# A change to a kernel

A Trainium2 kernel in raw Bass. Each change is traced through the code before it is run; then its result is given, and at the end why.

## The inputs

From the reference program:

~~~python
D_MODEL = 1024
BATCH = 1
SEQ = 1024
DEPTH = 1
CHUNK = 64
Q_BLOCK = 128
MLA_HEADS = 8
QK_NOPE_DIM = 64
QK_ROPE_DIM = 32
QK_HEAD_DIM = QK_NOPE_DIM + QK_ROPE_DIM
V_HEAD_DIM = 64
Q_LORA_RANK = 256
KV_LORA_RANK = 128
ROPE_THETA = 10000.0
CONV_WIDTH = D_MODEL // 2
CONV_KERNEL = 31
N_BRANCHES = 2
N_GROUPS = 4
EXPERTS_PER_GROUP = 8
N_EXPERTS = N_GROUPS * EXPERTS_PER_GROUP
TOP_K_IN_GROUP = 2
EXPERT_FF = 256
EPS = 1e-6
IN_SIZES = (Q_LORA_RANK, KV_LORA_RANK, QK_ROPE_DIM, 2 * CONV_WIDTH, N_BRANCHES * D_MODEL)
IN_COLS = sum(IN_SIZES)
IN_SPLITS = tuple(int(v) for v in np.cumsum(IN_SIZES)[:-1])
kernel_name = "hybrid_mla_conformer_hiermoe_block"
~~~

The reference program's inputs, by name, type and shape:

~~~text
x: float32 [1, 1024, 1024]
positions: int32 [1, 1024]
g_mix: float32 [1, 1024]
w_in: float32 [1, 1024, 3488]
g_q_lora: float32 [1, 256]
w_uq: float32 [1, 256, 768]
g_kv_lora: float32 [1, 128]
w_ukv: float32 [1, 128, 1024]
g_qk_q: float32 [1, 96]
g_qk_k: float32 [1, 96]
w_o_mla: float32 [1, 512, 1024]
w_dw: float32 [1, 31, 512]
b_dw: float32 [1, 512]
g_conv_ln: float32 [1, 512]
b_conv_ln: float32 [1, 512]
w_conv_out: float32 [1, 512, 1024]
b_gates: float32 [1, 2048]
w_out: float32 [1, 1024, 1024]
g_ffn: float32 [1, 1024]
w_group_router: float32 [1, 1024, 4]
b_group_router: float32 [1, 4]
w_expert_router: float32 [1, 1024, 32]
b_expert_router: float32 [1, 32]
w_e_gate: float32 [1, 32, 1024, 256]
w_e_up: float32 [1, 32, 1024, 256]
w_e_down: float32 [1, 32, 256, 1024]
~~~

## The kernel

This version passes the check below. Parts that the changes do not touch are left out, as marked.

~~~python
import concourse.bass as bass
from concourse import mybir
from contextlib import ExitStack
F32 = mybir.dt.float32
F32R = mybir.dt.float32r
BF16 = mybir.dt.bfloat16
I32 = mybir.dt.int32
U32 = mybir.dt.uint32
ALU = mybir.AluOpType
ACT = mybir.ActivationFunctionType
AX = mybir.AxisListType
P = 128
D = 1024
T = 1024
NTILE = T // P
KD = D // P
HEADS, NOPE, ROPE, VD = 8, 64, 32, 64
QK = NOPE + ROPE
HALF = ROPE // 2
QL, KVL = 256, 128
DOWN = QL + KVL + ROPE
CW = 512
NC = CW // P
TAPS = 31
PAD = TAPS - 1
NG, EPG, FF = 4, 8, 256
NE = NG * EPG
EPS = 1e-6
CHUNK = 64
MASKED = -1e30
THETA = 10000.0
MAXB = 2 * T // P + NE
SLOTS = 4
NBT = MAXB + SLOTS
GLU_UNITS = 2 * NC
GATE_UNITS = 2 * D // P
IN_UNITS = GLU_UNITS + GATE_UNITS
OUT_UNITS = D // P
TAPS_PER_UNIT = 7
LN_UNIT = 20
def build(nc, x, positions, g_mix, w_in, g_q_lora, w_uq, g_kv_lora, w_ukv, g_qk_q, g_qk_k,
# ... lines 42 to 44 left out
    K = 1024
    base = (nc.sbuf_base + 127) // 128 * 128
    at = {"top": base}
    def place(name, shape, dt, offset):
        return nc.alloc_sbuf_tensor_at(name, shape, dt, offset=offset)
    def room(nbytes):
        o = at["top"]
        at["top"] += (nbytes + 31) // 32 * 32
        assert at["top"] <= nc.sbuf_usable_end, at["top"]
        return o
    def small(name, shape, dt=F32):
        n = 2 if dt == BF16 else 4
        for s in shape[1:]:
            n *= s
        return place(name, shape, dt, room(n))
    R1 = room(64 * K)
    R2 = room(64 * K)
    R3 = room(32 * K)
    R6 = room(24 * K)
# ... lines 64 to 75 left out
    UW = T + PAD
    up = [place(f"up{c}", [P, UW], F32, o) for c, o in enumerate((R3 + 16 * K, R3 + 20 * K + 256, R2 + 48 * K, R2 + 56 * K))]
    sg = place("sg", [P, T], F32, R3 + 25 * K)
    QTO = room(8 * K)
    qT = place("qT", [P, 2, HEADS * P], F32, QTO)
    attnT = place("attnT", [P, 4, T], F32, R3 + 16 * K)
    kT = place("kT", [P, HEADS, T], F32, R1)
    vv = place("vv", [P, NTILE, HEADS * VD], F32, R1 + 32 * K)
    pr = place("pr", [P, 2, T], F32, R1 + 48 * K)
    pT = place("pT", [P, 2, T], F32, R1 + 56 * K)
    wuq = place("wuq", [P, 2, HEADS * QK], F32, R6)
    wukv = place("wukv", [P, HEADS * (NOPE + VD)], F32, R6 + 8 * K)
    qn = place("qn", [P, HEADS, QK], F32, R6 + 12 * K)
    kn = place("kn", [P, HEADS, QK], F32, R6 + 15 * K)
    sq2 = place("sq2", [P, HEADS, QK], F32, R6 + 18 * K)
    tmpr = place("tmpr", [P, HEADS, ROPE], F32, R6 + 21 * K)
# ... lines 92 to 104 left out
    WO = (R2, R2 + 24 * K, R1 + 32 * K, R6)
# ... lines 106 to 113 left out
    On = small("On", [P, HEADS * VD])
    QDO = room(NTILE * DOWN * 4)
    qd = place("qd", [P, NTILE, DOWN], F32, QDO)
    wout_hi = [place(f"wout_hi{k}", [P, D], F32R, o) for k, o in enumerate(
        (R6 + 8 * K, R6 + 16 * K, R6 + 12 * K, R6 + 20 * K, QTO, QTO + 4 * K, QDO, QDO + 4 * K))]
    ident = small("ident", [P, P])
    mean_w = small("mean_w", [P, P])
    mrow = small("mrow", [1, 2, P], BF16)
    before = small("before", [P, P], BF16)
    ones_b = small("ones_b", [P, P], BF16)
    one_row = small("one_row", [1, P])
    vecs = place("vecs", [48, P], F32, R6 + 14 * K)
    V_GM, V_BG, V_BD, V_GL, V_BL, V_GQ, V_GK, V_NQ, V_NK = 0, 8, 24, 28, 32, 36, 38, 39, 40
    NV = 41
# ... lines 128 to 131 left out
    posf = place("posf", [NTILE, P], F32, R6 + 15 * K + 512)
    posc = small("posc", [P, NTILE])
    gqk = small("gqk", [P, 2, QK])
    invf = small("invf", [P, HALF])
    ang = place("ang", [P, NTILE, HALF], F32, R2 + 36 * K)
    turns = place("turns", [P, NTILE, HALF], F32, R2 + 36 * K + 512)
    sincos = small("sincos", [P, 2, NTILE, HALF])
    krr = small("krr", [P, NTILE, ROPE])
    krt = place("krt", [P, NTILE, ROPE], F32, R3 + 29 * K)
    rtab = small("rtab", [P, 2, NTILE, ROPE])
    ss1 = small("ss1", [P, NTILE])
    rs1 = small("rs1", [P, NTILE])
    ss3 = small("ss3", [P, 3, NTILE])
# ... lines 145 to 150 left out
    lg = place("lg", [P, NTILE, NG], F32, R6 + 3 * K)
    le = place("le", [P, NTILE, NE], F32, R6 + 4 * K)
    pen = place("pen", [P, NTILE, NG], F32, R6 + 5 * K)
    tg = place("tg", [P, NTILE, NG], F32, R6 + 5 * K + 512)
    oh = [place(f"oh{i}", [P, NTILE, NE], F32, R3 + 12 * K + i * K) for i in range(2)]
    te = place("te", [P, NTILE, NE], F32, R3 + 14 * K)
    ab = small("ab", [P, NTILE, NE], BF16)
    s8 = [small(f"s8_{i}", [P, NTILE]) for i in range(6)]
    wt = small("wt", [P, 2, NTILE])
    pre = place("pre", [P, NTILE + 1, NE], F32, R3 + 17 * K)
    nb = small("nb", [P, NE])
    incl = small("incl", [P, NE])
    b128 = small("b128", [P, NE])
# ... lines 164 to 189 left out
    swt = small("swt", [P, NBT])
    wcol = [small(f"wcol{i}", [P, 1]) for i in range(2)]
    icol = [small(f"icol{i}", [P, 1], I32) for i in range(2)]
    rcol = [small(f"rcol{i}", [P, 1], I32) for i in range(2)]
    eps = small("eps", [P, 1])
    mhalf = small("mhalf", [P, 2, HEADS])
    tick_a, tick_d, tick_p = [small(f"tick_{e}", [1, 2]) for e in "adp"]
    h2_d = nc.dram_tensor("h2_rows", (T, D), F32, kind="Internal").ap()
    first_d = nc.dram_tensor("first", (2, P), F32, kind="Internal").ap()
    pb = nc.alloc_psum_tensor("pb", [P, 8, 512], F32)
    def banks(a, n):
        return pb[:, a:a + n, :].rearrange("p b f -> p (b f)")
    ctx = ExitStack()
    with ctx:
        ctx.enter_context(nc.allow_non_contiguous_dma(reason="small per-channel vectors"))
        def sem(name):
            return ctx.enter_context(nc.semaphore(name))
        x_in = [sem(f"x_in{j}") for j in range(NTILE)]
        small_in = sem("small_in")
# ... lines 209 to 220 left out
        u_hi, u_lo, u_mm, u_ev = [sem(n) for n in ("unit_hi", "unit_lo", "unit_mm", "unit_ev")]
# ... lines 222 to 225 left out
        ln_mu, ln_d, ln_sq, ln_var, ln_sd, ln_y, ln_u = [sem(n) for n in ("ln_mu", "ln_d", "ln_sq", "ln_var", "ln_sd", "ln_y", "ln_u")]
        m_full, m_free = sem("misc_full"), sem("misc_free")
        qk_raw, qk_sq, qk_ok, qT_ok = [sem(n) for n in ("qk_raw", "qk_sq", "qk_ok", "qT_ok")]
        sc_ok, mx_ok, ex_ok, pt_ok, pt_a, pt_d, pv_ok = [sem(n) for n in
            ("scores", "row_max", "probs", "probs_T_ps", "probs_T_a", "probs_T_d", "pv")]
        on_ok = sem("attn_norm")
        sp_hi, sp_lo = sem("branch_hi"), sem("branch_lo")
        yab, yab_used, mg_ok = sem("branches_ps"), sem("branches_used"), sem("merged")
        mg_hi_ok, mg_lo_ok, wo_hi_ok, wo_lo_ok = [sem(n) for n in ("merged_hi", "merged_lo", "wout_hi_ok", "wout_lo_ok")]
        x1_ps, x1_ok, ss7, rs7, h2_ok, h2t_ps, h2t_ok, lg_ps, lg_ok = [sem(n) for n in
            ("x1_ps", "x1_ok", "ss7", "rs7", "h2_ok", "h2T_ps", "h2T_ok", "logits_ps", "logits_ok")]
        r_in, r_exp, a_ok, rc_ps, route_ok = [sem(n) for n in ("r_in", "r_exp", "assign", "rank_ps", "route_ok")]
        ohpb_ok, slot_ps, iota_ok = [sem(n) for n in ("slot_factors", "slot_ps", "iota_ok")]
# ... lines 239 to 253 left out
        def unit_col(u):
            if u < GLU_UNITS:
                return DOWN + (CW if u % 2 == 0 else 0) + (u // 2) * P
            return DOWN + 2 * CW + (u - GLU_UNITS) * P
        PREP = ["qdT", "q0", "q1", "kv0", "kv1", "qT0", "qT1", "kT0", "kT1"]
        GU_BANK = (2, 6)
        WOUT_ORDER = (4, 5, 6, 7, 0, 1, 2, 3)
        EARLY = ((NTILE - 1) * HEADS + 4, (NTILE - 1) * HEADS + 5)
        def slots(j, h, part):
            got = [("oT", j - 1)] if (h, part) == (2, 1) and j else []
            nxt = {(0, 0): "qdT", (0, 1): "q0", (1, 0): "q1", (1, 1): "kv0", (2, 0): "kv1",
                   (4, 1): "qT0", (5, 0): "qT1", (5, 1): "kT0", (6, 0): "kT1"}
            return got + ([(nxt[h, part], j + 1)] if j + 1 < NTILE and (h, part) in nxt else [])
        order = [(k, 0) for k in PREP]
# ... lines 268 to 274 left out
        def _(sp):
# ... lines 276 to 290 left out
            for u in range(IN_UNITS):
# ... lines 292 to 294 left out
                sp.dma_start(ws_raw[:, u % 2, :, :], win_v[:, :, unit_col(u):unit_col(u) + P]).then_inc(ws_in[u % 2], 16)
            sp.wait_ge(u_hi, IN_UNITS)
            sp.wait_ge(u_lo, IN_UNITS)
            sp.dma_start(wuq[:, :, :], w_uq[0].rearrange("(k p) c -> p k c", p=P)).then_inc(uq_in, 16)
            sp.wait_ge(u_mm, IN_UNITS - 1)
            sp.dma_start(wukv[:, :], w_ukv[0]).then_inc(uq_in, 16)
            sp.wait_ge(m_full, at_stage["kT1", NTILE - 1] + 1)
            for c in range(OUT_UNITS):
                u = IN_UNITS + c
                if c >= 2:
                    sp.wait_ge(u_hi, u - 1)
                    sp.wait_ge(u_lo, u - 1)
                sp.dma_start(ws_raw[:, u % 2, 0:4, :], wo_v[:, :, c * P:(c + 1) * P]).then_inc(ws_in[u % 2], 16)
                sp.dma_start(ws_raw[:, u % 2, 4:8, :], wco_v[:, :, c * P:(c + 1) * P]).then_inc(ws_in[u % 2], 16)
                if c == 1:
                    sp.wait_ge(sp_hi, 4)
                    sp.wait_ge(sp_lo, 4)
                    sp.dma_start(wout[:, :, :], w_out[0].rearrange("(k p) c -> p k c", p=P)).then_inc(wout_in, 16)
            sp.wait_ge(u_mm, IN_UNITS + OUT_UNITS)
            sp.dma_start(wr[:, :, 0:NG], w_group_router[0].rearrange("(k p) c -> p k c", p=P)).then_inc(gff_in, 16)
            sp.dma_start(wr[:, :, NG:NG + NE], w_expert_router[0].rearrange("(k p) c -> p k c", p=P)).then_inc(gff_in, 16)
# ... lines 316 to 329 left out
            def load_expert(b, e, used):
                if used is not None:
                    sp.wait_ge(gu_ps, used)
                sp.dma_start(wgu[b][:, :, 0:FF], w_e_gate[0][bass.ds(e, 1), :, :].rearrange("e (k p) f -> p (e k) f", p=P)).then_inc(w_in0[b], 16)
                sp.dma_start(wgu[b][:, :, FF:2 * FF], w_e_up[0][bass.ds(e, 1), :, :].rearrange("e (k p) f -> p (e k) f", p=P)).then_inc(w_in0[b], 16)
                if used is not None:
                    sp.wait_ge(y_ps, used)
                sp.dma_start(wed[b][:, :, :], w_e_down[0][bass.ds(e, 1), :, :].rearrange("e (k p) f -> p (e k) f", p=P)).then_inc(w_in1[b], 16)
# ... lines 338 to 353 left out
        def _(pool):
            g = nc.gpsimd
            n = [0]
            def link(ins):
                n[0] += 1
                ins.then_inc(pch, 1)
                pool.wait_ge(pch, n[0])
            link(g.memset(ident[:, :], 0.0))
            g.affine_select(out=ident[:, :], in_=ident[:, :], compare_op=ALU.not_equal, fill=1.0, base=0,
                            pattern=[[-1, P]], channel_multiplier=1).then_inc(ident_ok, 1)
            g.memset(mean_w[:, :], 1.0 / CW)
            g.memset(tick_a[:, :], 0.0)
            g.memset(eps[:, :], EPS)
            g.memset(mhalf[:, :, :], -0.5)
            g.memset(tick_p[:, :], 0.0)
            for f in range(HALF):
                g.memset(invf[:, f:f + 1], float(THETA ** (-f / HALF)))
            g.memset(ones_b[:, :], 1.0)
            g.memset(one32[:, :], 1.0)
            g.memset(one_row[:, :], 1.0)
            link(g.memset(before[:, :], 0.0))
# ... lines 375 to 382 left out
            g.iota(io8[:, :], pattern=[[P, 8]], base=0, channel_multiplier=0, allow_small_or_imprecise_dtypes=True)
            g.iota(io4[:, :], pattern=[[SLOTS, MAXB // SLOTS]], base=0, channel_multiplier=0, allow_small_or_imprecise_dtypes=True).then_inc(consts, 1)
            def rstd(dst, src, count, power):
                link(g.tensor_scalar(dst, src, 1.0 / count, EPS, ALU.mult, ALU.add))
                return g.tensor_tensor(dst, dst, power, ALU.pow)
# ... lines 388 to 412 left out
            g.iota(iop[:, :], pattern=[[1, P]], base=0, channel_multiplier=0, allow_small_or_imprecise_dtypes=True)
            g.iota(iob[:, :], pattern=[[1, NBT]], base=0, channel_multiplier=0, allow_small_or_imprecise_dtypes=True).then_inc(iota_ok, 1)
            pool.wait_ge(a_ok, 1)
            for b in range(2):
                g.memset(hg[b][:, :], 0.0).then_inc(hg_zero, 1)
            for b in range(2):
                pool.dma_start(first_d[b:b + 1, :].rearrange("a p -> p a"), ident[:, 0:1]).then_inc(y_out[b], 16)
            for i in range(2):
                pool.wait_ge(h2_out[i], 16 * NTILE // 2)
            pool.wait_ge(route_ok, 1)
            ntrip = pool.value_load(ntrip_i[0:1, 0:1], min_val=2, max_val=MAXB // SLOTS)
            def gather(b, count):
                pool.wait_ge(ic_ok, count)
                pool.sem_inc(pch, 1)
                g.indirect_dma_start(out=hg[b][:, :], out_offset=None, in_=h2_d,
                                     in_offset=bass.IndirectOffsetOnAxis(ap=icol[b][:, 0:1].bitcast(U32), axis=0),
                                     bounds_check=T - 1, oob_is_err=False).then_inc(hg_in[b], 16)
            def scatter(b, count, before):
                pool.wait_ge(y_a, count + 1)
                pool.sem_inc(pch, 1)
                pool.wait_ge(y_d_ok, count + 1)
                pool.sem_inc(pch, 1)
                pool.wait_ge(y_out[1 - b], before)
                pool.sem_inc(pch, 1)
                g.indirect_dma_start(out=out[0], out_offset=bass.IndirectOffsetOnAxis(ap=rcol[b][:, 0:1].bitcast(U32), axis=0),
                                     in_=yb[b][:, :], in_offset=None, compute_op=ALU.add,
                                     bounds_check=T - 1, oob_is_err=False).then_inc(y_out[b], 16)
# ... lines 440 to 452 left out
        def _(act):
# ... lines 454 to 458 left out
            def sumsq(j):
                act.wait_ge(x_in[j], 16)
                if j:
                    act.wait_ge(s_ss, j)
                a.activation(sqj[:, :], xs[:, j, :], ACT.Square, accum_out=ss1[:, j:j + 1]).then_inc(s_ss, 1)
            def down_out(j):
                act.wait_ge(dn_ps, j + 1)
                a.activation(qd[:, j, :], pb[:, 6 + j % 2, 0:DOWN], ACT.Copy).then_inc(dn_ev, 1)
                act.wait_ge(dn_ev, j + 1)
                if j:
                    act.wait_ge(ss3_ok, j)
                for s, (lo, hi) in enumerate(((0, QL), (QL, QL + KVL), (QL + KVL, DOWN))):
                    i = a.activation(sq3[:, lo:hi], qd[:, j, lo:hi], ACT.Square, accum_out=ss3[:, s, j:j + 1])
                i.then_inc(ss3_ok, 1)
# ... lines 473 to 485 left out
            def unit_hi(u):
                act.wait_ge(ws_in[u % 2], 16 * (u // 2 + 1) if u < IN_UNITS else 16 * (IN_UNITS // 2) + 32 * ((u - IN_UNITS) // 2 + 1))
                if u >= 2:
                    act.wait_ge(u_mm, u - 1)
                a.activation(ws[0][:, u % 2, :, :], ws_raw[:, u % 2, :, :], ACT.Copy).then_inc(u_hi, 1)
            unit_hi(0)
            unit_hi(1)
            for u in range(IN_UNITS):
# ... lines 494 to 509 left out
                if u == 1:
                    act.wait_ge(sin_in, 1)
                    a.activation(sincos[:, :, :, :], sincos[:, :, :, :], ACT.Sin).then_inc(sin_ok, 1)
                if u == LN_UNIT:
                    for c in range(NC):
                        act.wait_ge(ln_d, c + 1)
                        a.activation(lnt[c][:, :], cv[:, c, :], ACT.Square).then_inc(ln_sq, 1)
                if u == LN_UNIT + 1:
                    act.wait_ge(ln_var, 1)
                    a.activation(lnr[:, :], banks(6, 2), ACT.Sqrt, bias=eps[:, :]).then_inc(ln_sd, 1)
                if u == LN_UNIT + 2:
                    for c in range(NC):
# ... lines 522 to 524 left out
            def misc(kind, t):
                s = at_stage[kind, t]
                M = pb[:, 7, :]
                if kind in ("q0", "q1"):
                    act.wait_ge(m_full, s + 1)
                    h = 4 * (kind == "q1")
                    a.activation(qn[:, h:h + 4, :], M[:, 0:4 * QK].rearrange("p (h c) -> p h c", h=4), ACT.Copy).then_inc(m_free, 1)
                    if kind == "q1":
                        act.wait_ge(m_free, s + 1)
                        if t:
                            act.wait_ge(head_ss, 2 * t)
                        a.activation(sq2[:, :, :], qn[:, :, :], ACT.Square).then_inc(qk_sq, 1)
                if kind in ("kv0", "kv1"):
                    act.wait_ge(m_full, s + 1)
                    h = 4 * (kind == "kv1")
                    kv = M.rearrange("p (h c) -> p h c", h=4)
                    a.activation(kn[:, h:h + 4, 0:NOPE], kv[:, :, 0:NOPE], ACT.Copy)
                    a.activation(vv[:, t, h * VD:(h + 4) * VD].rearrange("p (h c) -> p h c", h=4), kv[:, :, NOPE:], ACT.Copy).then_inc(m_free, 1)
                    if kind == "kv1":
                        act.wait_ge(m_free, s + 1)
                        act.wait_ge(head_ss, 2 * t + 1)
                        a.activation(sq2[:, :, 0:NOPE], kn[:, :, 0:NOPE], ACT.Square).then_inc(qk_sq, 1)
                if kind in ("qT0", "qT1"):
                    act.wait_ge(m_full, s + 1)
                    h = 4 * (kind == "qT1")
                    a.activation(qT[0:QK, t % 2, h * P:(h + 4) * P], M[0:QK, :], ACT.Copy, scale=vcol[0:QK, V_NQ:V_NQ + 1]).then_inc(m_free, 1)
                if kind == "oT":
                    act.wait_ge(m_full, s + 1)
                    a.activation(attnT[:, :, t * P:(t + 1) * P], M.rearrange("p (c t) -> p c t", c=4), ACT.Copy).then_inc(m_free, 1)
            def exps(n):
                j, h = divmod(n, HEADS)
                w = (j + 1) * P
                act.wait_ge(mx_ok, n + 1)
                if n >= 2:
                    act.wait_ge(pt_ok, n - 1)
                a.activation(pr[:, n % 2, 0:w], banks(2 * (n % 2), 2)[:, 0:w], ACT.Exp,
                             bias=nmax[:, n % 2:n % 2 + 1], accum_out=rsum[:, j % 2, h:h + 1]).then_inc(ex_ok, 1)
            for k in PREP:
                misc(k, 0)
            exps(0)
            exps(1)
            for n in range(NTILE * HEADS):
                j, h = divmod(n, HEADS)
                if j >= 4:
                    act.wait_ge(pt_ok, n + 1)
                    act.wait_ge(pv_ok, n - 1)
                    a.activation(pT[:, n % 2, 512:(j + 1) * P], banks(5, 1)[:, 0:(j + 1) * P - 512], ACT.Copy).then_inc(pt_a, 1)
                for k, t in slots(j, h, 0):
                    misc(k, t)
                if n + 2 < NTILE * HEADS:
                    exps(n + 2)
                for k, t in slots(j, h, 1):
                    misc(k, t)
                if n in EARLY:
                    unit_hi(IN_UNITS + EARLY.index(n))
            misc("oT", NTILE - 1)
            for c in range(2):
                a.activation(aT[0][:, 4 + 2 * c:6 + 2 * c, :], cv[:, 2 * c:2 * c + 2, :], ACT.Copy).then_inc(sp_hi, 1)
            act.wait_ge(m_free, len(order))
            for c in range(2):
                a.activation(aT[0][:, 2 * c:2 * c + 2, :], attnT[:, 2 * c:2 * c + 2, :], ACT.Copy).then_inc(sp_hi, 1)
            def wout_half(k):
                if k in (0, 2):
                    act.wait_ge(u_mm, IN_UNITS + OUT_UNITS - 1 + k // 2)
                a.activation(wout_hi[k][:, :], wout[:, k, :], ACT.Copy).then_inc(wo_hi_ok, 1)
            for c in range(OUT_UNITS):
                if c + 2 < OUT_UNITS:
# ... lines 592 to 599 left out
                act.wait_ge(mg_ok, c + 1)
                a.activation(mg[0][:, c, :], gates[:, c, :], ACT.Copy).then_inc(mg_hi_ok, 1)
            wout_half(2)
            wout_half(3)
            def half_two(j):
                act.wait_ge(h2t_ps, j + 1)
                if j >= 2:
                    act.wait_ge(lg_ps, j - 1)
                a.activation(h2T[:, j % 2, :, :], banks(4, 2).rearrange("p (k t) -> p k t", k=KD), ACT.Copy).then_inc(h2t_ok, 1)
            for j in range(NTILE):
                act.wait_ge(x1_ok, j + 1)
# ... lines 611 to 624 left out
            with act.Fori(0, ntrip) as i:
                for q in range(SLOTS):
# ... lines 627 to 630 left out
                    act.wait_ge(wc_ok, nth)
                    a.activation(yb[q % 2][:, 0:512], pb[:, 4, :], ACT.Copy, scale=wcol[q % 2][:, :]).then_inc(y_a, 1)
        @block.vector
        def _(dve):
            v = nc.vector
            n = [0]
            def link(ins):
                n[0] += 1
                ins.then_inc(dch, 1)
                dve.wait_ge(dch, n[0])
            def diagonal(j):
                dve.wait_ge(s_rs, j + 1)
                v.tensor_scalar(diag[:, j % 2, :], ident[:, :], rs1[:, j:j + 1], None, ALU.mult).then_inc(s_xn, 1)
            dve.wait_ge(ident_ok, 1)
            diagonal(0)
            dve.wait_ge(consts, 1)
            dve.wait_ge(small_in, 16 * 13)
            link(v.tensor_copy(posf[:, :], posi[:, :]))
            v.tensor_copy(posf[:, :], posf[:, :]).then_inc(vec_c, 1)
            dve.wait_ge(vec_t, 1)
            v.tensor_copy(vcol[:, 0:NV], pb[:, 6, 0:NV])
# ... lines 652 to 655 left out
            def lo_half(j):
                dve.wait_ge(s_hi, j + 1)
                v.tensor_tensor(hT[1][:, :, j * P:(j + 1) * P], hp[:, j % 2, :, :],
                                hT[0][:, :, j * P:(j + 1) * P].bitcast(F32), ALU.subtract).then_inc(s_lo, 1)
            diagonal(1)
            for j in range(NTILE):
# ... lines 662 to 669 left out
                if j == 0:
                    dve.wait_ge(dn_hi, 1)
                    v.tensor_tensor(wdn[1][:, :, :], wdn_raw[:, :, :], wdn[0][:, :, :].bitcast(F32), ALU.subtract).then_inc(dn_lo, 1)
                lo_half(j)
            def unit_lo(u):
                dve.wait_ge(u_hi, u + 1)
                if u >= 2:
                    dve.wait_ge(u_mm, u - 1)
                v.tensor_tensor(ws[1][:, u % 2, :, :], ws_raw[:, u % 2, :, :], ws[0][:, u % 2, :, :].bitcast(F32), ALU.subtract).then_inc(u_lo, 1)
            def tap(k):
                c, t = divmod(k, TAPS)
                w = dwc[:, t * NC + c:t * NC + c + 1]
                src = up[c][:, t:t + T]
                if t == 0:
                    link(v.tensor_scalar(cv[:, c, :], src, w, vcol[:, V_BD + c:V_BD + c + 1], ALU.mult, ALU.add))
                else:
                    i = v.scalar_tensor_tensor(out=cv[:, c, :], in0=src, scalar=w, in1=cv[:, c, :], op0=ALU.mult, op1=ALU.add)
                    if t < TAPS - 1:
                        link(i)
                    else:
                        i.then_inc(conv_done, 1)
            def rotary_angles():
# ... lines 692 to 695 left out
                TWO_PI = 6.283185307179586
# ... lines 697 to 704 left out
                PI = 3.1415925
# ... lines 706 to 713 left out
                def gain(w, half):
                    return gqk[:, w, NOPE + half * HALF:NOPE + (half + 1) * HALF].unsqueeze(1).broadcast_to([P, NTILE, HALF])
# ... lines 716 to 729 left out
            for u in range(IN_UNITS):
# ... lines 731 to 734 left out
                if u < GLU_UNITS and u % 2 == 1:
                    dve.wait_ge(u_mm, u + 1)
                    dve.wait_ge(u_ev, u)
                    v.memset(up[u // 2][:, 0:PAD], 0.0)
                    v.tensor_tensor(up[u // 2][:, PAD:UW], banks(2 * (u % 2) + 2, 2), sg[:, :], ALU.mult).then_inc(u_ev, 1)
                    dve.wait_ge(u_ev, u + 1)
                if u + 2 < IN_UNITS:
# ... lines 742 to 752 left out
                if u == LN_UNIT:
                    dve.wait_ge(ln_mu, 1)
                    for c in range(NC):
                        v.tensor_tensor(cv[:, c, :], cv[:, c, :], banks(0, 2), ALU.subtract).then_inc(ln_d, 1)
                if u == LN_UNIT + 1:
                    dve.wait_ge(ln_sd, 1)
# ... lines 759 to 763 left out
            def misc(kind, t):
                s = at_stage[kind, t]
                M = pb[:, 7, :]
                if kind == "qdT":
                    dve.wait_ge(m_full, s + 1)
                    v.tensor_tensor(qdT[:, :, :], M[:, 0:3 * P].rearrange("p (c t) -> p c t", c=3),
                                    vcol[:, V_GQ:V_GQ + 3].unsqueeze(2).broadcast_to([P, 3, P]), ALU.mult).then_inc(m_free, 1)
                if kind == "q1":
                    dve.wait_ge(qk_sq, 2 * t + 1)
                    v.reduce_sum(ssh[:, 0, :], sq2[:, :, :], axis=AX.X).then_inc(head_ss, 1)
                if kind == "kv1":
                    dve.wait_ge(qk_sq, 2 * t + 2)
                    link(v.reduce_sum(ssh[:, 1, :], sq2[:, :, 0:NOPE], axis=AX.X))
                    v.tensor_scalar(ssh[:, 1, :], ssh[:, 1, :], ss3[:, 2, t:t + 1], None, ALU.add).then_inc(head_ss, 1)
                if kind in ("kT0", "kT1"):
                    dve.wait_ge(m_full, s + 1)
                    h = 4 * (kind == "kT1")
                    v.tensor_scalar(kT[0:QK, h:h + 4, t * P:(t + 1) * P], M[0:QK, :].rearrange("p (h t) -> p h t", h=4),
                                    vcol[0:QK, V_NK:V_NK + 1], None, ALU.mult).then_inc(m_free, 1)
            def rowmax(n):
                j, h = divmod(n, HEADS)
                dve.wait_ge(sc_ok, n + 1)
                if n >= 2:
                    dve.wait_ge(ex_ok, n - 1)
                v.tensor_reduce(out=nmax[:, n % 2:n % 2 + 1], in_=banks(2 * (n % 2), 2)[:, 0:(j + 1) * P],
                                axis=AX.X, op=ALU.max, negate=True).then_inc(mx_ok, 1)
            for k in PREP:
                misc(k, 0)
            rowmax(0)
            rowmax(1)
            for m in range(NTILE * HEADS):
                j, h = divmod(m, HEADS)
                dve.wait_ge(pt_ok, m + 1)
                if m >= 2:
                    dve.wait_ge(pv_ok, m - 1)
                v.tensor_copy(pT[:, m % 2, 0:min(512, (j + 1) * P)], banks(4, 1)[:, 0:min(512, (j + 1) * P)]).then_inc(pt_d, 1)
                for k, t in slots(j, h, 0):
                    misc(k, t)
                if m + 2 < NTILE * HEADS:
                    rowmax(m + 2)
                for k, t in slots(j, h, 1):
                    misc(k, t)
                if m in EARLY:
                    unit_lo(IN_UNITS + EARLY.index(m))
                if h + 1 == HEADS:
                    dve.wait_ge(ex_ok, m + 1)
                    link(v.reciprocal(rinv[:, :], rsum[:, j % 2, :]))
                    dve.wait_ge(pv_ok, m + 1)
                    if j:
                        dve.wait_ge(m_free, at_stage["oT", j - 1] + 1)
                    v.tensor_tensor(On[:, :].rearrange("p (h c) -> p h c", h=HEADS), pb[:, 6, :].rearrange("p (h c) -> p h c", h=HEADS),
                                    rinv[:, :].unsqueeze(2).broadcast_to([P, HEADS, VD]), ALU.mult).then_inc(on_ok, 1)
            for c in range(2):
                dve.wait_ge(sp_hi, c + 1)
                v.tensor_tensor(aT[1][:, 4 + 2 * c:6 + 2 * c, :], cv[:, 2 * c:2 * c + 2, :], aT[0][:, 4 + 2 * c:6 + 2 * c, :].bitcast(F32), ALU.subtract).then_inc(sp_lo, 1)
            for c in range(2):
                dve.wait_ge(sp_hi, c + 3)
                v.tensor_tensor(aT[1][:, 2 * c:2 * c + 2, :], attnT[:, 2 * c:2 * c + 2, :], aT[0][:, 2 * c:2 * c + 2, :].bitcast(F32), ALU.subtract).then_inc(sp_lo, 1)
            def wout_rest(k, count):
                dve.wait_ge(wo_hi_ok, count)
                v.tensor_tensor(wout_lo[:, k, :], wout[:, k, :], wout_hi[k][:, :].bitcast(F32), ALU.subtract).then_inc(wo_lo_ok, 1)
            def merged_lo(c):
                dve.wait_ge(mg_hi_ok, c + 1)
                v.tensor_tensor(mg[1][:, c, :], gates[:, c, :], mg[0][:, c, :].bitcast(F32), ALU.subtract).then_inc(mg_lo_ok, 1)
            for c in range(OUT_UNITS):
                dve.wait_ge(u_mm, IN_UNITS + c + 1)
                v.tensor_tensor(gates[:, c, :], gates[:, c, :], banks(4 * (c % 2), 2), ALU.mult)
                v.tensor_tensor(gates[:, KD + c, :], gates[:, KD + c, :], banks(4 * (c % 2) + 2, 2), ALU.mult).then_inc(yab_used, 1)
                dve.wait_ge(yab_used, c + 1)
                v.tensor_tensor(gates[:, c, :], gates[:, c, :], gates[:, KD + c, :], ALU.add).then_inc(mg_ok, 1)
# ... lines 834 to 843 left out
            def logits_out(j):
                dve.wait_ge(lg_ps, j + 1)
                v.tensor_copy(lg[:, j, :], pb[:, 6, 0:NG])
                v.tensor_copy(le[:, j, :], pb[:, 6, NG:NG + NE]).then_inc(lg_ok, 1)
            dve.wait_ge(gff_in, 16 * 5)
            for j in range(NTILE):
                dve.wait_ge(x1_ps, j + 1)
                dve.wait_ge(xb_in[j % 2], 16 * (j // 2 + 1))
                v.tensor_tensor(x1[:, j, :], xb[:, j % 2, :], banks(2 * (j % 2), 2), ALU.add).then_inc(x1_ok, 1)
                dve.wait_ge(ss7, j + 1)
                dve.wait_ge(rs7, j + 1)
# ... lines 855 to 863 left out
            def bc(t, n):
                return t.unsqueeze(2).broadcast_to([P, NTILE, n])
            def row(t, n):
                return t.unsqueeze(1).broadcast_to([P, NTILE, n])
# ... lines 868 to 896 left out
            def block_experts(lo, hi):
                n = hi - lo
                link(v.tensor_tensor(cmpb[:, lo:hi, :], incl[0:1, :].unsqueeze(1).broadcast_to([1, n, NE]), iob[0:1, lo:hi].unsqueeze(2).broadcast_to([1, n, NE]), ALU.is_le))
                link(v.reduce_sum(bexp_f[:, lo:hi], cmpb[:, lo:hi, :], axis=AX.X))
                return v.tensor_scalar(bexp[:, lo:hi], bexp_f[:, lo:hi], float(NE - 1), None, ALU.min)
# ... lines 902 to 919 left out
            def flat(t):
                return t.rearrange("p c j -> p (c j)").unsqueeze(2)
            def count(t, n):
                return t.unsqueeze(1).broadcast_to([P, 2 * NTILE, n])
# ... lines 924 to 944 left out
            def gathered_T(b, count, col):
                dve.wait_ge(hgt_ps, count)
                v.tensor_copy(hgT[b][:, :, :], banks(0, 2).rearrange("p (k t) -> p k t", k=KD)).then_inc(hgt_ok, 1)
                v.tensor_scalar(icol[b][:, :], stok[:, bass.ds(col, 1)], 0.0, None, ALU.add).then_inc(ic_ok, 1)
# ... lines 949 to 965 left out
        def _(pe):
            t_ = nc.tensor
            def three(out, w, m, start, stop):
                t_.matmul(out, w(0), m(0), start=start, stop=False)
                t_.matmul(out, w(0), m(1), start=False, stop=False)
                return t_.matmul(out, w(1), m(0), start=False, stop=stop)
# ... lines 972 to 978 left out
            def scaled_T(j):
                pe.wait_ge(s_xn, j + 1)
                pe.wait_ge(x_in[j], 16)
                if j >= 2:
                    pe.wait_ge(s_hp, j - 1)
                for k in range(KD):
                    i = t_.matmul(banks(2 * (j % 2), 2)[:, k * P:(k + 1) * P], xs[:, j, k * P:(k + 1) * P], diag[:, j % 2, :], start=True, stop=True)
                i.then_inc(s_xt, 1)
# ... lines 987 to 1020 left out
            def misc(kind, t):
                s = at_stage[kind, t]
                M = pb[:, 7, :]
                if s:
                    pe.wait_ge(m_free, s)
                if kind == "qdT":
                    pe.wait_ge(qd_ok, 1)
                    for c in range(3):
                        i = t_.transpose(M[:, c * P:(c + 1) * P], qd[:, t, c * P:(c + 1) * P], ident[:, :])
                if kind in ("q0", "q1"):
                    pe.wait_ge(uq_in, 32)
                    c0 = 4 * QK * (kind == "q1")
                    for k in range(2):
                        i = t_.matmul(M[:, 0:4 * QK], qdT[:, k, :], wuq[:, k, c0:c0 + 4 * QK], start=(k == 0), stop=(k == 1))
                if kind in ("kv0", "kv1"):
                    c0 = 512 * (kind == "kv1")
                    i = t_.matmul(M, qdT[:, 2, :], wukv[:, c0:c0 + 512], start=True, stop=True)
                if kind in ("qT0", "qT1", "kT0", "kT1"):
                    src = qn if kind[0] == "q" else kn
                    pe.wait_ge(qk_ok, 2 * t + (1 if kind[0] == "q" else 2))
                    h0 = 4 * (kind[2] == "1")
                    for h in range(4):
                        i = t_.transpose(M[0:QK, h * P:(h + 1) * P], src[:, h0 + h, :], ident[:, :])
                if kind == "oT":
                    pe.wait_ge(on_ok, t + 1)
                    for c in range(4):
                        i = t_.transpose(M[:, c * P:(c + 1) * P], On[:, c * P:(c + 1) * P], ident[:, :])
                i.then_inc(m_full, 1)
            def scores(n):
                j, h = divmod(n, HEADS)
                w = (j + 1) * P
                if h == 0:
                    pe.wait_ge(m_free, at_stage["kT1", j] + 1)
                if n >= 2:
                    pe.wait_ge(ex_ok, n - 1)
                S = banks(2 * (n % 2), 2)
                for f in range(0, w, 512):
                    e = min(w, f + 512)
                    t_.matmul(S[:, f:e], qT[0:QK, j % 2, h * P:(h + 1) * P], kT[0:QK, h, f:e], start=True, stop=(e < w))
                t_.matmul(S[:, w - P:w], mrow[0:1, 0, :], mrow[0:1, 1, :], start=False, stop=True).then_inc(sc_ok, 1)
            def probs_T(n):
                j, h = divmod(n, HEADS)
                pe.wait_ge(ex_ok, n + 1)
                if n >= 1:
                    pe.wait_ge(pt_d, n)
                    if (n - 1) // HEADS >= 4:
                        pe.wait_ge(pt_a, n - 4 * HEADS)
                for k in range(j + 1):
                    i = t_.transpose(banks(4, 2)[:, k * P:(k + 1) * P], pr[:, n % 2, k * P:(k + 1) * P], ident[:, :])
                i.then_inc(pt_ok, 1)
            def pv(n):
                j, h = divmod(n, HEADS)
                pe.wait_ge(pt_d, n + 1)
                if j >= 4:
                    pe.wait_ge(pt_a, n + 1 - 4 * HEADS)
                if h == 0 and j:
                    pe.wait_ge(on_ok, j)
                for k in range(j + 1):
                    i = t_.matmul(pb[:, 6, h * VD:(h + 1) * VD], pT[:, n % 2, k * P:(k + 1) * P], vv[:, k, h * VD:(h + 1) * VD], start=(k == 0), stop=(k == j))
                i.then_inc(pv_ok, 1)
            pe.wait_ge(ln_y, 1)
            pe.wait_ge(u_ev, IN_UNITS)
            for k in PREP:
                misc(k, 0)
            scores(0)
            scores(1)
            for n in range(NTILE * HEADS):
                j, h = divmod(n, HEADS)
# ... lines 1089 to 1114 left out
            def h2_T(j):
                pe.wait_ge(h2_ok, j + 1)
                if j >= 1:
                    pe.wait_ge(h2t_ok, j)
                for k in range(KD):
                    i = t_.transpose(banks(4, 2)[:, k * P:(k + 1) * P], h2[:, j % 2, k * P:(k + 1) * P], ident[:, :])
                i.then_inc(h2t_ps, 1)
            def logits(j):
                pe.wait_ge(h2t_ok, j + 1)
                if j >= 1:
                    pe.wait_ge(lg_ok, j)
                for k in range(KD):
                    t_.matmul(pb[:, 6, 0:NG + NE], h2T[:, j % 2, k, :], wr[:, k, :], start=(k == 0), stop=False)
                t_.matmul(pb[:, 6, 0:NG + NE], one_row[0:1, :], br[0:1, :], start=False, stop=True).then_inc(lg_ps, 1)
            for j in range(NTILE):
                if j >= 2:
# ... lines 1131 to 1147 left out
            A = ab[:, :, :].rearrange("p j e -> p (j e)")
# ... lines 1149 to 1162 left out
            def gather_T(b, gathers):
                pe.wait_ge(hg_in[b], gathers)
                for k in range(KD):
                    i = t_.transpose(banks(0, 2)[:, k * P:(k + 1) * P], hg[b][:, k * P:(k + 1) * P], ident[:, :])
                i.then_inc(hgt_ps, 1)
            def gate_up(q, i, hgts):
                pe.wait_ge(w_in0[q], i * 32 + 32)
                pe.wait_ge(hgt_ok, hgts)
                for k in range(KD):
                    m = t_.matmul(pb[:, GU_BANK[q % 2], :], hgT[q % 2][:, k, :], wgu[q][:, k, :], start=(k == 0), stop=(k == KD - 1))
                m.then_inc(gu_ps, 1)
# ... lines 1174 to 1201 left out
_INS = ["x", "positions", "g_mix", "w_in", "g_q_lora", "w_uq", "g_kv_lora", "w_ukv", "g_qk_q", "g_qk_k",
# ... lines 1203 to 1205 left out
_OUTS = [((1, T, D), "float32")]
def kernel(**inputs):
# ... lines 1208 to 1212 left out
    for name in _INS:
        a = np.ascontiguousarray(inputs[name])
        arrays[f"in_{name}"] = a
        args.append(nc.dram_tensor(f"in_{name}", a.shape, mybir.dt.from_np(a.dtype), kind="ExternalInput").ap())
    for i, (shape, dtype) in enumerate(_OUTS):
        args.append(nc.dram_tensor(f"out_{i}", shape, mybir.dt.from_np(np.dtype(dtype)), kind="ExternalOutput").ap())
# ... lines 1219 to 1222 left out
~~~

## The check

Each version is built for the chip and then run in the instruction-level simulator with its race detector on. The run must end, and the outputs must be finite and agree with the reference within bounds. A version can fail by a data race, a semaphore race, a deadlock, NaN or inf, wrong values, a read of memory that it has not written, or a refusal by the build. The simulator fills memory that was never written with NaN and refuses most reads of bytes that still belong to an earlier tile. The race detector takes semaphore waits and drains, with what follows from them, as order. Queue order serves between TensorE's matmuls and transposes, except in the row-tile case below; on another engine it does not order a compute instruction's write after an earlier compute instruction's read, whatever the distance. It also counts as data races, when nothing orders them, two engines on one PSUM bank and 32-partition quadrant, reads included; two matmuls from different row tiles of one tiling mode into one bank and quadrant; and two Pool instructions in which different Q7 cores both read or both write the same 16 partitions, the cores being counted from each operand's start partition. A wait on an engine's compute instruction covers its earlier compute instructions. Most reads of SBUF or PSUM bytes last written under another tensor's name are refused, padding included.

## Change 1, to the kernel above

~~~diff
--- before.py
+++ after.py
@@ -82,6 +82,8 @@
     kT = place("kT", [P, HEADS, T], F32, R1)
     vv = place("vv", [P, NTILE, HEADS * VD], F32, R1 + 32 * K)
     pr = place("pr", [P, 2, T], F32, R1 + 48 * K)
+    ph = [place("ph0", [P, 512], F32R, R6 + 6 * K), place("ph1", [P, 512], F32R, room(2 * K))]
+    pl = place("pl", [P, 2, T], F32R, R1 + 48 * K)
     pT = place("pT", [P, 2, T], F32, R1 + 56 * K)
     wuq = place("wuq", [P, 2, HEADS * QK], F32, R6)
     wukv = place("wukv", [P, HEADS * (NOPE + VD)], F32, R6 + 8 * K)
@@ -117,6 +119,7 @@
     wout_hi = [place(f"wout_hi{k}", [P, D], F32R, o) for k, o in enumerate(
         (R6 + 8 * K, R6 + 16 * K, R6 + 12 * K, R6 + 20 * K, QTO, QTO + 4 * K, QDO, QDO + 4 * K))]
     ident = small("ident", [P, P])
+    ident_r = small("ident_r", [P, P], F32R)
     mean_w = small("mean_w", [P, P])
     mrow = small("mrow", [1, 2, P], BF16)
     before = small("before", [P, P], BF16)
@@ -135,7 +138,7 @@
     invf = small("invf", [P, HALF])
     ang = place("ang", [P, NTILE, HALF], F32, R2 + 36 * K)
     turns = place("turns", [P, NTILE, HALF], F32, R2 + 36 * K + 512)
-    sincos = small("sincos", [P, 2, NTILE, HALF])
+    sincos = place("sincos", [P, 2, NTILE, HALF], F32, R3 + 30 * K)
     krr = small("krr", [P, NTILE, ROPE])
     krt = place("krt", [P, NTILE, ROPE], F32, R3 + 29 * K)
     rtab = small("rtab", [P, 2, NTILE, ROPE])
@@ -154,7 +157,7 @@
     tg = place("tg", [P, NTILE, NG], F32, R6 + 5 * K + 512)
     oh = [place(f"oh{i}", [P, NTILE, NE], F32, R3 + 12 * K + i * K) for i in range(2)]
     te = place("te", [P, NTILE, NE], F32, R3 + 14 * K)
-    ab = small("ab", [P, NTILE, NE], BF16)
+    ab = place("ab", [P, NTILE, NE], BF16, R3 + 19 * K)
     s8 = [small(f"s8_{i}", [P, NTILE]) for i in range(6)]
     wt = small("wt", [P, 2, NTILE])
     pre = place("pre", [P, NTILE + 1, NE], F32, R3 + 17 * K)
@@ -193,7 +196,6 @@
     rcol = [small(f"rcol{i}", [P, 1], I32) for i in range(2)]
     eps = small("eps", [P, 1])
     mhalf = small("mhalf", [P, 2, HEADS])
-    tick_a, tick_d, tick_p = [small(f"tick_{e}", [1, 2]) for e in "adp"]
     h2_d = nc.dram_tensor("h2_rows", (T, D), F32, kind="Internal").ap()
     first_d = nc.dram_tensor("first", (2, P), F32, kind="Internal").ap()
     pb = nc.alloc_psum_tensor("pb", [P, 8, 512], F32)
@@ -229,6 +231,7 @@
         sc_ok, mx_ok, ex_ok, pt_ok, pt_a, pt_d, pv_ok = [sem(n) for n in
             ("scores", "row_max", "probs", "probs_T_ps", "probs_T_a", "probs_T_d", "pv")]
         on_ok = sem("attn_norm")
+        ph_ok, pl_ok, idr_ok = sem("probs_hi"), sem("probs_lo"), sem("identity_r")
         sp_hi, sp_lo = sem("branch_hi"), sem("branch_lo")
         yab, yab_used, mg_ok = sem("branches_ps"), sem("branches_used"), sem("merged")
         mg_hi_ok, mg_lo_ok, wo_hi_ok, wo_lo_ok = [sem(n) for n in ("merged_hi", "merged_lo", "wout_hi_ok", "wout_lo_ok")]
@@ -258,7 +261,7 @@
         PREP = ["qdT", "q0", "q1", "kv0", "kv1", "qT0", "qT1", "kT0", "kT1"]
         GU_BANK = (2, 6)
         WOUT_ORDER = (4, 5, 6, 7, 0, 1, 2, 3)
-        EARLY = ((NTILE - 1) * HEADS + 4, (NTILE - 1) * HEADS + 5)
+        EARLY = (NTILE - 1) * HEADS + 4
         def slots(j, h, part):
             got = [("oT", j - 1)] if (h, part) == (2, 1) and j else []
             nxt = {(0, 0): "qdT", (0, 1): "q0", (1, 0): "q1", (1, 1): "kv0", (2, 0): "kv1",
@@ -301,6 +304,8 @@
             sp.wait_ge(m_full, at_stage["kT1", NTILE - 1] + 1)
             for c in range(OUT_UNITS):
                 u = IN_UNITS + c
+                if c == 1:
+                    sp.wait_ge(pt_ok, NTILE * HEADS)
                 if c >= 2:
                     sp.wait_ge(u_hi, u - 1)
                     sp.wait_ge(u_lo, u - 1)
@@ -362,10 +367,8 @@
             g.affine_select(out=ident[:, :], in_=ident[:, :], compare_op=ALU.not_equal, fill=1.0, base=0,
                             pattern=[[-1, P]], channel_multiplier=1).then_inc(ident_ok, 1)
             g.memset(mean_w[:, :], 1.0 / CW)
-            g.memset(tick_a[:, :], 0.0)
             g.memset(eps[:, :], EPS)
             g.memset(mhalf[:, :, :], -0.5)
-            g.memset(tick_p[:, :], 0.0)
             for f in range(HALF):
                 g.memset(invf[:, f:f + 1], float(THETA ** (-f / HALF)))
             g.memset(ones_b[:, :], 1.0)
@@ -559,12 +562,24 @@
                     act.wait_ge(pt_ok, n - 1)
                 a.activation(pr[:, n % 2, 0:w], banks(2 * (n % 2), 2)[:, 0:w], ACT.Exp,
                              bias=nmax[:, n % 2:n % 2 + 1], accum_out=rsum[:, j % 2, h:h + 1]).then_inc(ex_ok, 1)
+            def probs_hi(n):
+                w = (n // HEADS + 1) * P
+                act.wait_ge(ex_ok, n + 1)
+                if n:
+                    act.wait_ge(pt_ok, n)
+                i = a.activation(ph[0][:, 0:min(w, 512)], pr[:, n % 2, 0:min(w, 512)], ACT.Copy)
+                if w > 512:
+                    i = a.activation(ph[1][:, 0:w - 512], pr[:, n % 2, 512:w], ACT.Copy)
+                i.then_inc(ph_ok, 1)
             for k in PREP:
                 misc(k, 0)
             exps(0)
             exps(1)
+            probs_hi(0)
             for n in range(NTILE * HEADS):
                 j, h = divmod(n, HEADS)
+                if n + 1 < NTILE * HEADS:
+                    probs_hi(n + 1)
                 if j >= 4:
                     act.wait_ge(pt_ok, n + 1)
                     act.wait_ge(pv_ok, n - 1)
@@ -575,12 +590,13 @@
                     exps(n + 2)
                 for k, t in slots(j, h, 1):
                     misc(k, t)
-                if n in EARLY:
-                    unit_hi(IN_UNITS + EARLY.index(n))
+                if n == EARLY:
+                    unit_hi(IN_UNITS)
             misc("oT", NTILE - 1)
             for c in range(2):
                 a.activation(aT[0][:, 4 + 2 * c:6 + 2 * c, :], cv[:, 2 * c:2 * c + 2, :], ACT.Copy).then_inc(sp_hi, 1)
             act.wait_ge(m_free, len(order))
+            unit_hi(IN_UNITS + 1)
             for c in range(2):
                 a.activation(aT[0][:, 2 * c:2 * c + 2, :], attnT[:, 2 * c:2 * c + 2, :], ACT.Copy).then_inc(sp_hi, 1)
             def wout_half(k):
@@ -642,6 +658,7 @@
                 dve.wait_ge(s_rs, j + 1)
                 v.tensor_scalar(diag[:, j % 2, :], ident[:, :], rs1[:, j:j + 1], None, ALU.mult).then_inc(s_xn, 1)
             dve.wait_ge(ident_ok, 1)
+            v.tensor_copy(ident_r[:, :], ident[:, :]).then_inc(idr_ok, 1)
             diagonal(0)
             dve.wait_ge(consts, 1)
             dve.wait_ge(small_in, 16 * 13)
@@ -789,22 +806,32 @@
                                 axis=AX.X, op=ALU.max, negate=True).then_inc(mx_ok, 1)
             for k in PREP:
                 misc(k, 0)
+            def probs_lo(n):
+                w = (n // HEADS + 1) * P
+                dve.wait_ge(ph_ok, n + 1)
+                for o in range(0, w, 512):
+                    e = min(w, o + 512)
+                    i = v.tensor_tensor(pl[:, n % 2, o:e], pr[:, n % 2, o:e], ph[o // 512][:, 0:e - o].bitcast(F32), ALU.subtract)
+                i.then_inc(pl_ok, 1)
             rowmax(0)
             rowmax(1)
+            probs_lo(0)
             for m in range(NTILE * HEADS):
                 j, h = divmod(m, HEADS)
                 dve.wait_ge(pt_ok, m + 1)
                 if m >= 2:
                     dve.wait_ge(pv_ok, m - 1)
                 v.tensor_copy(pT[:, m % 2, 0:min(512, (j + 1) * P)], banks(4, 1)[:, 0:min(512, (j + 1) * P)]).then_inc(pt_d, 1)
+                if m + 1 < NTILE * HEADS:
+                    probs_lo(m + 1)
                 for k, t in slots(j, h, 0):
                     misc(k, t)
                 if m + 2 < NTILE * HEADS:
                     rowmax(m + 2)
                 for k, t in slots(j, h, 1):
                     misc(k, t)
-                if m in EARLY:
-                    unit_lo(IN_UNITS + EARLY.index(m))
+                if m == EARLY:
+                    unit_lo(IN_UNITS)
                 if h + 1 == HEADS:
                     dve.wait_ge(ex_ok, m + 1)
                     link(v.reciprocal(rinv[:, :], rsum[:, j % 2, :]))
@@ -819,6 +846,7 @@
             for c in range(2):
                 dve.wait_ge(sp_hi, c + 3)
                 v.tensor_tensor(aT[1][:, 2 * c:2 * c + 2, :], attnT[:, 2 * c:2 * c + 2, :], aT[0][:, 2 * c:2 * c + 2, :].bitcast(F32), ALU.subtract).then_inc(sp_lo, 1)
+            unit_lo(IN_UNITS + 1)
             def wout_rest(k, count):
                 dve.wait_ge(wo_hi_ok, count)
                 v.tensor_tensor(wout_lo[:, k, :], wout[:, k, :], wout_hi[k][:, :].bitcast(F32), ALU.subtract).then_inc(wo_lo_ok, 1)
@@ -1060,13 +1088,15 @@
                 t_.matmul(S[:, w - P:w], mrow[0:1, 0, :], mrow[0:1, 1, :], start=False, stop=True).then_inc(sc_ok, 1)
             def probs_T(n):
                 j, h = divmod(n, HEADS)
-                pe.wait_ge(ex_ok, n + 1)
+                pe.wait_ge(pl_ok, n + 1)
                 if n >= 1:
                     pe.wait_ge(pt_d, n)
                     if (n - 1) // HEADS >= 4:
                         pe.wait_ge(pt_a, n - 4 * HEADS)
                 for k in range(j + 1):
-                    i = t_.transpose(banks(4, 2)[:, k * P:(k + 1) * P], pr[:, n % 2, k * P:(k + 1) * P], ident[:, :])
+                    o = k % 4 * P
+                    t_.matmul(banks(4, 2)[:, k * P:(k + 1) * P], ph[k // 4][:, o:o + P], ident_r[:, :], start=True, stop=False)
+                    i = t_.matmul(banks(4, 2)[:, k * P:(k + 1) * P], pl[:, n % 2, k * P:(k + 1) * P], ident_r[:, :], start=False, stop=True)
                 i.then_inc(pt_ok, 1)
             def pv(n):
                 j, h = divmod(n, HEADS)
@@ -1079,6 +1109,7 @@
                     i = t_.matmul(pb[:, 6, h * VD:(h + 1) * VD], pT[:, n % 2, k * P:(k + 1) * P], vv[:, k, h * VD:(h + 1) * VD], start=(k == 0), stop=(k == j))
                 i.then_inc(pv_ok, 1)
             pe.wait_ge(ln_y, 1)
+            pe.wait_ge(idr_ok, 1)
             pe.wait_ge(u_ev, IN_UNITS)
             for k in PREP:
                 misc(k, 0)
~~~

### Trace

1. The hunks in order.
   - `ph[0]` (F32R [P,512], `R6 + 6 * K`), `ph[1]` (fresh 2 KiB), and `pl` (F32R, `R1 + 48 * K`, the bytes of `pr`).
   - `ident_r`, 512 B.
   - `sincos` moves to `R3 + 30 * K`.
   - `ab` moves to `R3 + 19 * K`.
   - The three `tick` tensors go.
   - Semaphores `ph_ok`, `pl_ok`, `idr_ok` are added.
   - `EARLY` becomes the integer 60.
   - SP waits `pt_ok` 64 at c == 1.
   - Two tick memsets go.
   - ACT gains `probs_hi`; `unit_hi(25)` moves after the attention loop.
   - DVE gains the `ident_r` copy and `probs_lo`; `unit_lo(25)` moves.
   - PE `probs_T` uses two F32R matmuls per block into banks 4 and 5, and waits `pl_ok`; PE waits `idr_ok`.

2. Space. Added: 2048 + 512 = 2560 B. Removed: `sincos` 2·8·16·4 = 1024, `ab` 8·32·2 = 512, ticks 3·32 = 96, together 1632 B. The growth is 928 B. The total cannot be formed, because lines 128-131, 145-150 and 164-189 are left out. The growth is small.

3. `ph[0]` occupies R6+6K to R6+8K. `wuq` is 2·768·4 = 6144 B, ending exactly at R6+6K, and `wukv` starts at R6+8K. The `wuq` load waits `u_hi` and `u_lo` for all units, which fits `ws_raw` (2 slots of 4 KiB) lying there; its declaration is left out. Would the slot 1 load (c = 1, u = 25) hit `ph[0]`? It now sits behind `sp.wait_ge(pt_ok, NTILE * HEADS)`. pt_ok 64 means `probs_T(63)` has finished, and that followed pl_ok 64, so the DVE and PE reads of `ph` are both over. In the other direction, `probs_hi(0)` follows ex_ok 1, which follows `scores(0)`, which lies behind PE's unit work and `u_ev`. Old reads of slot 1 by `unit_lo(23)` are over by then.

4. Does this SP wait close a cycle with `unit_hi(25)`? ACT order after the loop: `oT` 7, sp_hi 1 and 2, m_free full, then `unit_hi(25)`, which waits ws_in[1] for c = 1. SP issues both c = 1 loads before its wait for sp_hi 4, and pt_ok 64 does not depend on unit 25. So `unit_hi(25)` runs, followed by sp_hi 3 and 4. Its u_mm wait is 24, already reached by IN_UNITS. DVE does sp_lo 1 to 4, then `unit_lo(25)` waits u_hi 26. SP at c = 2 (u = 26) waits u_hi 25 and u_lo 25, given by unit 24 at n = 60. No cycle. The ws_in targets keep their values because the order of loads is unchanged.

5. `pr` and `pl` share bytes. Per n: `exps(n)` writes `pr`; `probs_hi(n)` waits ex_ok n+1 and reads `pr`; `probs_lo(n)` waits ph_ok n+1, reads `pr` and `ph`, and writes `pl`; `probs_T(n)` waits pl_ok n+1 and reads `pl`. Is any byte read under the wrong name? `pr` is read only before `pl` overwrites it, and `pl` only after. With w = 640 (n = 32), `probs_lo` runs 0:512 then 512:640; the first write does not touch the second read. In and out are the same element positions, 4 bytes each, so there is no shifted overlap. `exps(n+2)` rewrites `pr` after `pt_ok` n+1, which covers `probs_T(n)` and, through pl_ok, the reads by DVE and ACT.

6. `ph` is single buffered. `probs_hi(1)` at iteration 0 waits pt_ok 1, so PE is done with `ph` for n = 0, and DVE's read preceded pl_ok 1. At n = 63 it waits pt_ok 63. For w ≤ 512 only `ph[0]` is written, and `ph[k // 4]` reads only index 0 for k ≤ 3. At j = 7, `ph[1][0:512]` is written and k = 4..7 read all of it.

7. Deadlock in the loop. ACT iteration n starts with `probs_hi(n+1)`: ex_ok n+2 comes from `exps(n+1)`, already issued; pt_ok n+1 needs `probs_T(n)`. That needs pl_ok n+1, from `probs_lo(n)` in DVE iteration n-1 just after the pT copy, which needs ph_ok n+1 from ACT iteration n-1. Trip 0: `probs_hi(0)`, `probs_lo(0)`, `probs_T(0)`, then pt_ok 1 releases `probs_hi(1)` and the DVE copy. Trip 32: ACT's second wait for pt_ok 33 is already met; pv_ok 31 is an old wait. Trip 63 skips both new calls. Could the h = 7 normalisation block the chain? DVE gives `probs_lo(m+1)` before waiting pv_ok m+1, so PE may run `probs_T(m+1)` first or `pv(m)` first. PE's loop body, lines 1089-1114, is left out. For j ≥ 4 the old ACT code already waited pt_ok n+1 at this place. A misc at iteration n waits only for the one before it, and those are drained in earlier ACT and DVE iterations.

8. Operands and values. `t_.matmul(out, ph block, ident_r)` computes ph.T @ I, out[key, query], the same as the transpose. Both operands are F32R, K = 128 on partitions, N = 128, output fp32 in one bank. ACT Copy and DVE subtract into F32R tensors are the form used by `ws` and `aT`. hi + lo restores the probability to about fp32 precision.

9. Accumulation bits. For each k, `start=True` then immediately `start=False` on the same 128 columns. The Trainium skill's PSUM page says the first clears the bits of the whole bank but keeps the data, then sets its own columns. The second therefore adds. The next k clears bits of finished blocks only, whose data stays. Banks 4 and 5 are reused behind pt_d n and pt_a, unchanged.

10. `ident_r`: DVE waits ident_ok, copies, increments idr_ok; PE waits 1 before any `probs_T`. Written once, never aliased. The removed tick memsets carry no semaphore. `EARLY` as an integer matches both `n == EARLY` and `m == EARLY`.

11. `sincos` at R3+30K to 31K: `krt` ends at R3+30K, `sg` ends at R3+29K, `up[1]` ends near R3+24.4K. `attnT` (R3+16K to 32K) covers it, but first gets data at `oT` 0, in attention, after the tables have made the q and k that feed it. Occupants of that kilobyte before the unit loop, and the body of `rotary_angles`, are left out.

12. `ab` at R3+19K to 19.5K: `pre` is 9·32·4 = 1152 B from R3+17K, ending at R3+18K+128; `te` ends at R3+15K. `attnT` is last read for aT before merging, far ahead of routing. Its bf16 offset is aligned. Tensors in lines 164-189 cannot be checked.

13. Later owners of the probability bytes: any split into that area on DVE follows pt_ok 64, on ACT follows `oT` 7. Nothing new reads them afterwards.

14. Weighing. No printed line gives a fault. The riskiest new access is the in-place `pl` write over `pr`, closed by `dve.wait_ge(ph_ok, n + 1)` before it and by `pt_ok` before the next `exps`. What remains open is the placement of `sincos` and `ab` among tensors not shown, and the space total. The forecast is a pass.

Verdict before the run: it passes the check (chance of passing: 77 in 100).

### Result

The version passed the check.

## Why change 1 passed

A near version failed with a data race:

~~~text
RaceCondition: Single-core race (core 0)
WRITE(ws_raw_59) without proper synchronization with prior op READ(ph0_74) which is DVE instruction #473, but this WRITE is only synchronized with DVE instructions through #471. The current op is SDMA packets on HWDGE queue of SP (qSPDynamicHW) engines 0,1,2,3,4,5,6,7,8,9,10,11,12,13,14,15 (#46 on engine 0).
Prior Instruction I-3142 : DVE TensorTensor wait:S[probs_hi]>=56 out=[dt.float32r@pl_76_set+1024:[[2048, 128], [1, 512]]] in=[dt.float32@pr_73_set+1024:[[2048, 128], [1, 512]], dt.float32@ph0_74_set:[[512, 128], [1, 512]]] op=AluOpType.subtract 
[cut]
~~~

From that version to this one:

~~~diff
--- before.py
+++ after.py
@@ -202,5 +202,4 @@
     def banks(a, n):
         return pb[:, a:a + n, :].rearrange("p b f -> p (b f)")
-    print("TOP", at["top"], nc.sbuf_usable_end)
     ctx = ExitStack()
     with ctx:
@@ -263,5 +262,5 @@
         GU_BANK = (2, 6)
         WOUT_ORDER = (4, 5, 6, 7, 0, 1, 2, 3)
-        EARLY = ((NTILE - 1) * HEADS + 4, (NTILE - 1) * HEADS + 5)
+        EARLY = (NTILE - 1) * HEADS + 4
         def slots(j, h, part):
             got = [("oT", j - 1)] if (h, part) == (2, 1) and j else []
@@ -306,4 +305,6 @@
             for c in range(OUT_UNITS):
                 u = IN_UNITS + c
+                if c == 1:
+                    sp.wait_ge(pt_ok, NTILE * HEADS)
                 if c >= 2:
                     sp.wait_ge(u_hi, u - 1)
@@ -590,10 +591,11 @@
                 for k, t in slots(j, h, 1):
                     misc(k, t)
-                if n in EARLY:
-                    unit_hi(IN_UNITS + EARLY.index(n))
+                if n == EARLY:
+                    unit_hi(IN_UNITS)
             misc("oT", NTILE - 1)
             for c in range(2):
                 a.activation(aT[0][:, 4 + 2 * c:6 + 2 * c, :], cv[:, 2 * c:2 * c + 2, :], ACT.Copy).then_inc(sp_hi, 1)
             act.wait_ge(m_free, len(order))
+            unit_hi(IN_UNITS + 1)
             for c in range(2):
                 a.activation(aT[0][:, 2 * c:2 * c + 2, :], attnT[:, 2 * c:2 * c + 2, :], ACT.Copy).then_inc(sp_hi, 1)
@@ -829,6 +831,6 @@
                 for k, t in slots(j, h, 1):
                     misc(k, t)
-                if m in EARLY:
-                    unit_lo(IN_UNITS + EARLY.index(m))
+                if m == EARLY:
+                    unit_lo(IN_UNITS)
                 if h + 1 == HEADS:
                     dve.wait_ge(ex_ok, m + 1)
@@ -845,4 +847,5 @@
                 dve.wait_ge(sp_hi, c + 3)
                 v.tensor_tensor(aT[1][:, 2 * c:2 * c + 2, :], attnT[:, 2 * c:2 * c + 2, :], aT[0][:, 2 * c:2 * c + 2, :].bitcast(F32), ALU.subtract).then_inc(sp_lo, 1)
+            unit_lo(IN_UNITS + 1)
             def wout_rest(k, count):
                 dve.wait_ge(wo_hi_ok, count)
~~~

The weakest place is `ph0`, at `R6 + 6 * K`. The message shows that `ws_raw` covers these bytes, though its declaration is left out. The load of unit 25 into `ws_raw` must not land while `ph0` is live. The line that holds it back is `sp.wait_ge(pt_ok, NTILE * HEADS)` at c == 1. The count 64 follows `probs_T(63)`, which waited `pl_ok` 64, so every DVE read and PE read of `ph0` is over.

The near version lacked that wait. SP went ahead once the stage `kT1` of the last tile had raised `m_full`, in iteration 54. The message names the DVE subtract with `S[probs_hi]>=56`, which is `probs_lo(55)`: slot 1, first 512 columns. It was DVE #473, while the write was ordered only through #471. The rule comes from the check's text and the message: a DMA write needs a semaphore path from an earlier read by another engine's compute instruction.

The other edits go with the wait. With `unit_hi(25)` still at n = 61, ACT would wait for a load that itself waits for `pt_ok` 64, while `probs_T(62)` needs `probs_hi(62)`, which ACT has run, but `probs_T(63)` needs `probs_hi(63)`, still behind it: a cycle (not run). Hence `unit_hi(IN_UNITS + 1)` and `unit_lo(IN_UNITS + 1)` moved past the loop.

On a chip. No chip run of this version is shown, and a pass in the simulator leaves that open.

The trace in hindsight. The forecast was right. Step 3 decided it: it asked whether the slot 1 load hits `ph[0]` and closed it with the `pt_ok` 64 wait, the exact place where the near version raced. Step 4 rightly showed that the wait makes no cycle.
Step 7 is false in "waits only for the one before it": `misc("kv1", t)` on ACT waits for its own stage's `m_full`, its own `m_free` and `head_ss` at 2t + 1.
Steps 3, 7, 11, 12 and 13 rested partly on left-out lines. The pass settles, for the simulator, the space total and the new places of `sincos` and `ab`; the message confirms that `ws_raw` shares bytes with `ph0`.

To carry over. When a new buffer is placed over bytes that a DMA later refills, check that the refill waits on a semaphore reached only after the buffer's last reader. Then check that no engine waits for that refill before doing the work that raises the semaphore.
